# A change to a kernel

A Trainium2 kernel in Tile for eight cores. Each change is traced through the code before it is run; then its result is given, and at the end why.

## The inputs

From the reference program:

~~~python
D_MODEL = 1024
BATCH = 1
SEQ = 512
DEPTH = 2
CTX_LEN = 256
GRID_W = 64
HEAD_DIM = 64
NA_HEADS = 8
NA_WIDTH = NA_HEADS * HEAD_DIM
NA_KH = 8
NA_KW = 16
LRU_WIDTH = D_MODEL // 2
LRU_BLOCKS = 8
LRU_BLOCK_DIM = LRU_WIDTH // LRU_BLOCKS
LRU_C = 8.0
CONV_W = 4
SWA_Q_HEADS = 8
SWA_KV_HEADS = 2
SWA_Q_WIDTH = SWA_Q_HEADS * HEAD_DIM
SWA_KV_WIDTH = SWA_KV_HEADS * HEAD_DIM
SWA_WINDOW = 128
SWA_BLOCK = 128
ROPE_BASE = 10000.0
D_FF = 4 * D_MODEL
NORM_EPS = 1e-6
MASK_VALUE = -1e30
IN_SIZES = (NA_WIDTH, NA_WIDTH, NA_WIDTH, LRU_WIDTH, LRU_WIDTH, SWA_Q_WIDTH, SWA_KV_WIDTH, SWA_KV_WIDTH, D_MODEL, D_MODEL, D_MODEL)
IN_SPLITS = tuple(sum(IN_SIZES[:i + 1]) for i in range(len(IN_SIZES) - 1))
IN_WIDTH = sum(IN_SIZES)
BRANCH_SIZES = (NA_WIDTH, LRU_WIDTH, SWA_Q_WIDTH)
BRANCH_SPLITS = (NA_WIDTH, NA_WIDTH + LRU_WIDTH)
MIX_WIDTH = sum(BRANCH_SIZES)
kernel_name = 'hybrid_natten_rglru_swa_prefix_dit'
_drawn_inputs = setup_float32
def setup_float32(seed: int = 0) -> dict:
    key = jax.random.key(0)
    ks = jax.random.split(key, 24)
    f32 = jnp.float32
    L = DEPTH
    def nrm(k, shape, s):
        return s * jax.random.normal(k, shape, f32)
    u = jax.random.uniform(ks[16], (L, 2, LRU_WIDTH), f32, 0.9, 0.999)
    a0 = u ** (1.0 / LRU_C)
    lru_lambda = jnp.log(a0) - jnp.log1p(-a0)
    return {
        'x': nrm(ks[0], (BATCH, SEQ, D_MODEL), 1.0),
        'c': nrm(ks[1], (BATCH, D_MODEL), 1.0),
        'ctx': nrm(ks[2], (BATCH, CTX_LEN, D_MODEL), 1.0),
        'c_ctx': nrm(ks[3], (D_MODEL,), 1.0),
        'w_mod': nrm(ks[4], (L, D_MODEL, 6 * D_MODEL), 0.5 * D_MODEL ** -0.5),
        'b_mod': nrm(ks[5], (L, 6 * D_MODEL), 0.02),
        'norm1_g': 1.0 + nrm(ks[6], (L, D_MODEL), 0.05),
        'norm2_g': 1.0 + nrm(ks[7], (L, D_MODEL), 0.05),
        'w_in': nrm(ks[8], (L, D_MODEL, IN_WIDTH), D_MODEL ** -0.5),
        'na_rpb': nrm(ks[9], (L, NA_HEADS, 2 * NA_KH - 1, 2 * NA_KW - 1), 0.1),
        'conv_w': nrm(ks[10], (L, CONV_W, LRU_WIDTH), CONV_W ** -0.5),
        'conv_b': nrm(ks[11], (L, LRU_WIDTH), 0.01),
        'lru_wa': nrm(ks[12], (L, 2, LRU_BLOCKS, LRU_BLOCK_DIM, LRU_BLOCK_DIM), LRU_BLOCK_DIM ** -0.5),
        'lru_ba': nrm(ks[13], (L, 2, LRU_WIDTH), 0.01),
        'lru_wx': nrm(ks[14], (L, 2, LRU_BLOCKS, LRU_BLOCK_DIM, LRU_BLOCK_DIM), LRU_BLOCK_DIM ** -0.5),
        'lru_bx': nrm(ks[15], (L, 2, LRU_WIDTH), 0.01),
        'lru_lambda': lru_lambda,
        'swa_sink': nrm(ks[17], (L, SWA_Q_HEADS), 0.5),
        'w_branch': nrm(ks[18], (L, MIX_WIDTH, D_MODEL), NA_WIDTH ** -0.5),
        'w_out': nrm(ks[19], (L, D_MODEL, D_MODEL), D_MODEL ** -0.5),
        'w_ff1': nrm(ks[20], (L, D_MODEL, D_FF), D_MODEL ** -0.5),
        'w_ff2': nrm(ks[21], (L, D_FF, D_MODEL), D_FF ** -0.5),
        'final_g': 1.0 + nrm(ks[22], (D_MODEL,), 0.05),
    }
def setup_float32(seed=0):
    import zlib
    import numpy as np
    out = dict(_drawn_inputs(seed))
    spreads = {}
    factors = {'na_rpb': 35.434, 'conv_b': 3.243, 'lru_ba': 64.0, 'lru_bx': 38.828, 'swa_sink': 64.0}
    for name, (base, spread) in spreads.items():
        noise = np.random.default_rng([zlib.crc32(name.encode()), seed]).standard_normal(out[name].shape)
        drawn = base * np.exp(spread * noise) if base else spread * noise
        out[name] = jnp.asarray(drawn.astype(out[name].dtype))
    for name, factor in factors.items():
        out[name] = (out[name] * factor).astype(out[name].dtype)
    return out
def setup_inputs():
    return {k: jnp.asarray(v).astype(jnp.bfloat16) for k, v in setup_float32(0).items()}
~~~

## The kernel

This version passes the check below. Parts that the changes do not touch are left out, as marked.

~~~python
import numpy as np
import ml_dtypes
import concourse.bass as bass
from concourse import mybir
AF = mybir.ActivationFunctionType
OP = mybir.AluOpType
BF = mybir.dt.bfloat16
F32 = mybir.dt.float32
PS = bass.MemoryType.PSUM
G8 = [list(range(8))]
RANKS = ("core_a", "core_b", "hbm")
NEG = -1e30
# ... lines 13 to 20 stand in the diff
        "lru_wa": (None, None, RANKS, None, None),
        "lru_ba": (None, None, RANKS),
        "lru_wx": (None, None, RANKS, None, None),
        "lru_bx": (None, None, RANKS),
        "lru_lambda": (None, None, RANKS),
        "swa_sink": (None, RANKS),
        "w_branch": (None, None, RANKS),
        "w_ff1": (None, None, RANKS),
        "w_ff2": (None, RANKS, None),
    }
def _tables():
# ... lines 32 to 40 left out
    for v, b in enumerate((0, 1, 3)):
        for p in range(128):
            qc = 16 * b + p // 8
            st = min(max(qc - 8, 0), 48)
# ... lines 45 to 52 left out
    row, col = (t // 64).astype(np.float32), (t % 64).astype(np.float32)
# ... lines 54 to 62 left out
def kernel(tc, ins, outs):
    nc = tc.nc
    V, A, P, T = nc.vector, nc.scalar, nc.gpsimd, nc.tensor
    tb_np, tf_np = _tables()
    tb_d = nc.inline_tensor(tb_np, name="tabs_b")
    tf_d = nc.inline_tensor(tf_np, name="tabs_f")
    import contextlib
# ... lines 70 to 112 stand in the diff
        def after(dmas, ins_):
            for d in dmas:
                tc.add_manual_dep(d.ins, ins_.ins.name, SYNC, reason="load after")
        pid = nc.sync.partition_id()
        kvo = nc.sync.snap((pid // 4) * 64)
        o64 = nc.sync.snap(pid * 64)
        o128 = nc.sync.snap(pid * 128)
        SRC = [(2560, o64, 64), (3072, kvo, 64), (0, o64, 64), (512, o64, 64), (1024, o64, 64), (3200, kvo, 64),
               (1536, o64, 64), (2048, o64, 64), (3328, o128, 128), (4352, o128, 128), (5376, o128, 128)]
        def load_win(l):
            win[l] = cp.tile([128, 8, 896], BF, name=f"win{l}", tag="win")
            w = ins["w_in"][l].rearrange("(k p) f -> p k f", p=128)
            col = [sum(n for _, _, n in SRC[:i]) for i in range(len(SRC))]
            ds = []
            for i in (6, 7, 0, 1, 2, 3, 4, 5, 8, 9, 10):
                base, off, n = SRC[i]
                ds.append(nc.sync.dma_start(out=win[l][:, :, col[i]:col[i] + n], in_=w[:, :, bass.ds(off + base, n)]))
            return ds
        def load_rest(l):
            wbr[l] = cp.tile([128, 3, 4, 128], BF, name=f"wbr{l}", tag="wbr")
            wout[l] = cp.tile([128, 8, 1024], BF, name=f"wout{l}", tag="wA")
            wf1[l] = cp.tile([128, 8, 512], BF, name=f"wf1{l}", tag="wf1")
            wf2[l] = cp.tile([128, 4, 1024], BF, name=f"wf2{l}", tag="wf2")
            ds = []
            dma = lambda **k: ds.append(nc.sync.dma_start(**k))
            dma(out=wbr[l][:], in_=ins["w_branch"][l].rearrange("(g p c) n -> p g c n", p=128, c=4))
            for i in range(4):
                dma(out=wout[l][:, 2 * i:2 * i + 2, :],
                                  in_=ins["w_out"][l].rearrange("(k p) f -> p k f", p=128)[:, 2 * i:2 * i + 2, :])
            for i in range(2):
                dma(out=wf1[l][:, 4 * i:4 * i + 4, :],
                                  in_=ins["w_ff1"][l].rearrange("(k p) f -> p k f", p=128)[:, 4 * i:4 * i + 4, :])
            for i in range(2):
                dma(out=wf2[l][:, 2 * i:2 * i + 2, :],
                                  in_=ins["w_ff2"][l].rearrange("(k p) f -> p k f", p=128)[:, 2 * i:2 * i + 2, :])
# ... lines 148 to 154 stand in the diff
            dma(out=rows2[8:10, 0:64], in_=ins["conv_b"][:])
            dma(out=rows2[8:10, 64:128], in_=ins["conv_b"][:])
            dma(out=rows2[10:12, :], in_=ins["lru_ba"].rearrange("l d c -> l (d c)"))
            dma(out=rows2[12:14, :], in_=ins["lru_bx"].rearrange("l d c -> l (d c)"))
            dma(out=rows2[14:16, :], in_=ins["lru_lambda"].rearrange("l d c -> l (d c)"))
            for i, nm in enumerate(("lru_wa", "lru_wx")):
                dma(out=wlru[:, i, :, :, :].rearrange("c l d e -> c (l d) e"), in_=ins[nm].rearrange("l d n c e -> c (l d n) e"))
# ... lines 162 to 167 stand in the diff
                    dma(out=raw[qr:128:8, l, :, :], in_=src)
        rows2 = cp.tile([40, 128], BF, name="rows2")
        V.memset(rows2[:], 0.0)
        sink_row = cp.tile([1, 2], BF, name="sink_row")
        padr = cp.tile([15, 2, 64], BF, name="padr")
        pad_d = nc.dram_tensor("pad_d", [15, 2, 64], BF)
        raw = cp.tile([128, 2, 8, 32], BF, name="raw")
        idb = tb[:, 0:128]
        idf = cp.tile([128, 128], F32, name="idf")
        V.tensor_copy(out=idf[:], in_=idb)
        ones = cp.tile([128, 128], BF, name="ones")
        V.memset(ones[:], 1.0)
        om = cp.tile([128, 1], BF, name="om")
# ... lines 181 to 200 stand in the diff
        NA_ = 8 * NT
        xT = {}
        for s in "cab":
            pt = ptt.tile([128, 8, NT], BF, name="xt", tag="ptt")
            for k in range(8):
                T.transpose(pt[:, k, :], xin[s][:, k * 128:(k + 1) * 128], idb[0:NT, 0:NT])
            xT[s] = cp.tile([128, 8, NT], F32, name=f"x0{s}", tag="x" + s, bufs=2)
            V.tensor_copy(out=xT[s][:], in_=pt[:])
        modf = [cp.tile([128, 6, 8, 2], F32, name=f"modf{l}") for l in range(2)]
# ... lines 210 to 228 stand in the diff
            V.tensor_scalar(out=gh[l][:], in0=modf[l][:, 2, :, :], scalar1=0.5, scalar2=None, op0=OP.mult)
        def norm(s, x, gain, shift, name, dt=BF):
# ... lines 231 to 252 stand in the diff
        WH = {"a": 0, "b": 0, "c": 1}
        def gather_h(s, h, name):
            n = NT
            H = wk.tile([128, 8, 8, n], BF, name=name, tag="big" + s, bufs=2)
            with tc.collective(replica_groups=G8, shared_outs=[H[:]], sems=1, stream="h" + s) as cc:
                cc.remote_dma_broadcast_einops(H[:].rearrange("p r k t -> p r (k t)"), h[:].rearrange("p k t -> p (k t)"),
# ... lines 259 to 265 stand in the diff
            for v, (j0, w) in enumerate(((8, 24), (0, 32), (0, 24))):
                P.tensor_tensor(out=nb[:, v, 256:256 + 8 * w].rearrange("p (j r) -> p r j", r=8), in0=raw[:, l, :, ::-1][:, :, j0:j0 + w],
                                in1=tb[:, 384 + 32 * v + j0:384 + 32 * v + j0 + w].unsqueeze(1).to_broadcast([128, 8, w]), op=OP.add)
            return nb
        late_ins = {}
        def late_consts():
            p2 = ptt.tile([128, 40], BF, name="p2", tag="ptt")
            T.transpose(p2[:], rows2[:], idb[0:40, 0:40])
            V.tensor_copy(out=prm2[:], in_=p2[:])
            lam = prm2[:, LAM:LAM + 2]
# ... lines 276 to 302 left out
        rot = {"S": 0, "M": 0, "N": 0, "C": 0}
        def copy_out(i, out, in_):
            if i % 2:
                V.tensor_copy(out=out, in_=in_)
            else:
                A.copy(out=out, in_=in_)
        def attend(kind, sink, pieces, masks, vchunks, y_out):
# ... lines 310 to 315 left out
            col = 0
            for pc, mk in zip(pieces, masks):
# ... lines 318 to 323 left out
                m = wk.tile([128, 1], F32, name="mx", bufs=6)
                init = mx[:] if mx is not None else (sink if sink is not None else 1e30)
                V.tensor_tensor_reduce(out=buf[:, col:col + n], in0=s[:, 0:n], in1=mk, scale=-1.0, scalar=init,
                                       op0=OP.add, op1=OP.min, accum_out=m[:])
                mx = m
                col += n
            w = col + (1 if sink is not None else 0)
            pr = wk.tile([128, 642], BF, name="pr", bufs=2)
            sm = wk.tile([128, 1], F32, name="sm", bufs=4)
# ... lines 333 to 339 stand in the diff
            ptb = wk.tile([128, 5, 128], BF, name="ptb", bufs=2)
            i = 0
            while i < len(vchunks):
                j = i
                while j < len(vchunks) and vchunks[j][1] == vchunks[i][1]:
                    j += 1
                kk = vchunks[i][1]
                copy_out(rot["N"] + rot["S"] + rot["M"] + i, ptb[0:kk, i:j, :], pt[0:kk, i:j, :])
                i = j
            for i, (o, kk, v) in enumerate(vchunks):
                T.matmul(y_out, v, ptb[0:kk, i, :], start=(i == 0), stop=(i == len(vchunks) - 1))
        STR = "cab"
        HALF = {"a": 0, "b": 1}
        OFF = {"c": 0, "a": 256, "b": 512}
        def start_layer(s, l):
            h = norm(s, xT[s], g1p[l][:, :, WH[s]], modf[l][:, 0, :, WH[s]], "h1" + s)
            return gather_h(s, h, "H" + s)
        H = {}
        hops = {}
# ... lines 359 to 380 stand in the diff
                    T.matmul(p[0:m, :], win[l][:, k, c0:c0 + m], H[s][:, :, k, :], start=(k == 0), stop=(k == 7))
                return p
            xpc = wk.tile([64, 259], BF, name="xpc")
            xpl = wk.tile([64, 515], BF, name="xpl")
            for xp, n in ((xpc, 256), (xpl, 512)):
                P.memset(xp[:, 0:2], 0.0)
                P.memset(xp[:, n + 2:n + 3], 0.0)
# ... lines 388 to 402 left out
            def conv_gates(xp, o, n):
                pu = acc((128, n))
                for i in range(4):
                    T.matmul(pu[:], dw[:, l, i, :, :].rearrange("p a b -> p (a b)"), xp[:, i:i + n], start=(i == 0), stop=(i == 3))
                op = A.activation(out=u[:, o:o + n], in_=pu[:], func=AF.Identity, bias=prm2[:, CB + l:CB + 1 + l])
                for i, dst in ((0, tr), (1, ti)):
                    pg = acc((128, n))
# ... lines 410 to 415 stand in the diff
                ls = slice(256 * h_, 256 * h_ + 256) if s != "c" else None
                p = proj(s, 384)
                A.copy(out=(xpc[:, 2:258] if s == "c" else xpl[:, 2 + 256 * h_:258 + 256 * h_]), in_=p[0:64, :])
                if need_q:
                    V.tensor_copy(out=gbx[:, OFF[s]:OFF[s] + 256], in_=p[64:128, :])
                if s == "c":
                    conv_gates(xpc, 0, 256)
                p = proj(s, 0)
# ... lines 424 to 448 left out
                if s == "c":
                    A.copy(out=vTc[:], in_=p[:])
                    pv = ptt.tile([128, 2, 128], BF, name="pv", tag="ptt")
                    for i in range(2):
                        T.transpose(pv[:, i, :], vTc[:, 128 * i:128 * i + 128], idb)
                    V.tensor_copy(out=vc[:], in_=pv[:])
                else:
                    V.tensor_copy(out=vT[0:64, :].rearrange("p (c r) -> p r c", r=8)[:, 4 * h_:4 * h_ + 4, :], in_=rm(p[0:64, :]))
                    A.copy(out=vT[64:128, ls], in_=p[64:128, :])
# ... lines 458 to 463 stand in the diff
            bb = wk.tile([128, 768], BF, name="bb")
            A.activation(out=Th[:], in_=tr[:], func=AF.Tanh, bias=hc[:, 0, l:l + 1], scale=hc[:, 0, l:l + 1])
            A.activation(out=E[:], in_=tr[:], func=AF.Exp, bias=hc[:, 2, l:l + 1], scale=hc[:, 2, l:l + 1])
            A.activation(out=av[:], in_=tr[:], func=AF.Exp, bias=hc[:, 1, l:l + 1], scale=hc[:, 1, l:l + 1])
            V.scalar_tensor_tensor(out=E[:], in0=E[:], scalar=1.0, in1=Th[:], op0=OP.add, op1=OP.mult)
            V.scalar_tensor_tensor(out=bb[:], in0=ti[:], scalar=1.0, in1=u[:], op0=OP.add, op1=OP.mult)
            A.activation(out=mu[:], in_=E[:], func=AF.Sqrt, scale=0.25)
            V.tensor_tensor(out=bb[:], in0=bb[:], in1=mu[:], op=OP.mult)
# ... lines 472 to 474 left out
            V.tensor_tensor_scan(out=hh[64:128, 767:255:-1], data0=av[64:128, 767:255:-1], data1=bb[64:128, 767:255:-1],
                                 initial=hh[64:128, 0:1], op0=OP.mult, op1=OP.add)
            f0 = 256 if last else 0
            gq = wk.tile([64, 768], F32, name="gq", tag="t3", bufs=5)
            gt = wk.tile([64, 768], BF, name="gt")
            A.activation(out=gq[:, f0:], in_=gbx[:, f0:], func=AF.Square)
            P.tensor_scalar(out=gq[:, f0:], in0=gq[:, f0:], scalar1=0.044715, scalar2=1.0, op0=OP.mult, op1=OP.add)
            P.tensor_tensor(out=gq[:, f0:], in0=gq[:, f0:], in1=gbx[:, f0:], op=OP.mult)
            A.activation(out=gt[:, f0:], in_=gq[:, f0:], func=AF.Tanh, scale=0.7978845608028654)
# ... lines 484 to 492 stand in the diff
            def send_y(s, g):
                with tc.collective(replica_groups=G8, shared_outs=[Y[s][g][:]], sems=1, stream=f"y{s}{g}") as cc:
                    cc.remote_dma_broadcast_einops(Y[s][g][:], yT[s][g][:], remote_sem=cc.sems[0],
                                                   repeat="R (p g) t -> S (R p) g t", sizes={"g": 4, "p": 16})
                    cc.wait_inc(cc.sems[0], 16, acquire=[Y[s][g][:]])
            for s in streams:
# ... lines 499 to 585 stand in the diff
                    for i in range(2):
                        attend("C", None if g == 0 else nsk, [[(q[:, 128 * i:128 * i + 128], k[:], 256)]], [m1[:, 0:256]],
# ... lines 588 to 593 stand in the diff
                T.transpose(vnp[0:w, b, :], vT[0:64, c0:c0 + w], idb[0:64, 0:64])
            V.tensor_copy(out=vna[:, 1:4, :], in_=vnp[:, 1:4, :])
            V.tensor_copy(out=vna[0:64, 0, :], in_=vnp[0:64, 0, :])
            V.tensor_copy(out=vna[0:64, 4, :], in_=vnp[0:64, 4, :])
            vsp = ptt.tile([128, 4, 64], BF, name="vsp", tag="ptt")
            vsw = wk.tile([128, 4, 64], BF, name="vsw")
            for b in range(4):
                T.transpose(vsp[:, b, :], vT[64:128, 128 * b:128 * b + 128], idb[64:128, 64:128])
            V.tensor_copy(out=vsw[:], in_=vsp[:])
            py = pyy.tile([64, 512], F32, name="py", tag="py")
# ... lines 604 to 614 left out
            def swa(n, yo):
# ... lines 616 to 620 left out
                for i, bl in enumerate(range(lo, hi)):
                    vch.append((256 + 128 * i, 128, vsw[:, bl, :]))
                if n == 0:
                    attend("S", nsk, [[cx, kb(0, 2)]], [m0[:]], vch, yo)
                elif n == 3:
# ... lines 626 to 635 stand in the diff
                    n = 2 * HALF[s] + i
# ... lines 637 to 654 stand in the diff
~~~

## The check

Each version is built for the chip and then run in the instruction-level simulator with its race detector on. The run must end, and the outputs must be finite and agree with the reference within bounds. A version can fail by a data race, a semaphore race, a deadlock, NaN or inf, wrong values, a read of memory that it has not written, or a refusal by the build. The simulator fills memory that was never written with NaN and refuses most reads of bytes that still belong to an earlier tile. Tile gives a tile its slot at its first write; tiles of one tag take their slots in the order in which the code first writes them, while other ready work may be reordered; a deadlock over slots is found when the kernel is built.

## Change 1, to the kernel above

~~~diff
--- before.py
+++ after.py
@@ -13,8 +13,9 @@
 def input_shard_spec():
     return {
         "ctx": (None, RANKS, None),
-        "w_mod": (None, None, RANKS),
-        "b_mod": (None, RANKS),
+        "c": (None, RANKS),
+        "c_ctx": (RANKS,),
+        "w_mod": (None, RANKS, None),
         "na_rpb": (None, RANKS, None, None),
         "conv_w": (None, None, RANKS),
         "conv_b": (None, RANKS),
@@ -70,43 +71,40 @@
     with contextlib.ExitStack() as es:
         cp = es.enter_context(tc.tile_pool(name="const", bufs=1))
         wk = es.enter_context(tc.tile_pool(name="work", bufs=1))
-        pa = es.enter_context(tc.tile_pool(name="pa", bufs=3, space=PS))
+        pa = es.enter_context(tc.tile_pool(name="pa", bufs=2, space=PS))
+        pch = es.enter_context(tc.tile_pool(name="pch", bufs=1, space=PS))
         pss = es.enter_context(tc.tile_pool(name="pss", bufs=2, space=PS))
         ptt = es.enter_context(tc.tile_pool(name="ptt", bufs=2, space=PS))
         pyy = es.enter_context(tc.tile_pool(name="pyy", bufs=1, space=PS))
+        chain = pch.tile([128, 512], F32, name="chain")
+        STAT = {"c": 256, "a": 320, "b": 384}
         def acc(shape=(128, 512), dt=F32):
             return pa.tile(list(shape), dt, name="acc", tag="acc")
+        r1 = lambda ap: ap.rearrange("(k p) -> k p", p=128)
+        cT = cp.tile([128, 2], BF, name="cT")
+        nc.sync.dma_start(out=cT[:, 0:1], in_=ins["c"][0].rearrange("(p o) -> p o", o=1))
+        nc.sync.dma_start(out=cT[:, 1:2], in_=ins["c_ctx"].rearrange("(p o) -> p o", o=1))
+        wmod = [cp.tile([128, 6144], BF, name=f"wmod{l}", tag="wmod") for l in range(1)] + [None]
+        def load_wmod(l, a, b):
+            if wmod[l] is None:
+                wmod[l] = cp.tile([128, 6144], BF, name=f"wmod{l}", tag="wmod")
+            return nc.sync.dma_start(out=wmod[l][:, a:b], in_=ins["w_mod"][l][:, a:b])
+        load_wmod(0, 0, 2048)
+        xin = {s: wk.tile([32, 1024], BF, name="xin" + s, tag="big" + s, bufs=2) for s in "cab"}
+        tb = cp.tile([128, 736], BF, name="tb")
+        rows = cp.tile([112, 128], BF, name="rows")
+        nc.scalar.dma_start(out=tb[:], in_=tb_d[:])
+        nc.sync.dma_start(out=xin["c"][:], in_=ins["ctx"][0])
+        nc.scalar.dma_start(out=rows[0:96, :], in_=ins["b_mod"].rearrange("l (j p) -> (l j) p", p=128))
+        nc.scalar.dma_start(out=rows[96:112, :], in_=ins["norm1_g"].rearrange("l (k p) -> (l k) p", p=128))
+        o32 = nc.sync.snap(nc.sync.partition_id() * 32)
+        nc.sync.dma_start(out=xin["a"][:], in_=ins["x"][0, bass.ds(o32, 32), :])
+        nc.sync.dma_start(out=xin["b"][:], in_=ins["x"][0, bass.ds(o32 + 256, 32), :])
         warm = cp.tile([1, 1], F32, name="warm")
         V.memset(warm[:], 0.0)
         A.activation(out=warm[:], in_=warm[:], func=AF.Tanh)
-        rows = cp.tile([96, 128], BF, name="rows")
-        V.memset(rows[:], 0.0)
-        r1 = lambda ap: ap.rearrange("(k p) -> k p", p=128)
-        nc.sync.dma_start(out=rows[0:8, :], in_=ins["c"][0].rearrange("(k p) -> k p", p=128))
-        nc.sync.dma_start(out=rows[8:16, :], in_=r1(ins["c_ctx"]))
-        xin = {s: wk.tile([32, 1024], BF, name="xin" + s, tag="big" + s, bufs=2) for s in "cab"}
-        tb = cp.tile([128, 736], BF, name="tb")
-        o32 = nc.scalar.snap(nc.scalar.partition_id() * 32)
-        nc.scalar.dma_start(out=xin["c"][:], in_=ins["ctx"][0])
-        nc.scalar.dma_start(out=tb[:], in_=tb_d[:])
-        nc.scalar.dma_start(out=xin["a"][:], in_=ins["x"][0, bass.ds(o32, 32), :])
-        nc.scalar.dma_start(out=xin["b"][:], in_=ins["x"][0, bass.ds(o32 + 256, 32), :])
-        wmod = [None, None]
-        def load_wmod(l, n=4):
-            wmod[l] = cp.tile([128, 8, 768], BF, name=f"wmod{l}", tag="wA")
-            ds = []
-            for i in range(n):
-                s = 8 // n
-                ds.append(nc.sync.dma_start(
-                    out=wmod[l][:, i * s:(i + 1) * s, :],
-                    in_=ins["w_mod"][l].rearrange("(k p) f -> p k f", p=128)[:, i * s:(i + 1) * s, :]))
-            return ds
-        load_wmod(0)
-        nc.scalar.dma_start(out=rows[68:80, :], in_=ins["b_mod"].rearrange("l (j p) -> (l j) p", p=128))
-        nc.scalar.dma_start(out=rows[16:32, :], in_=ins["norm1_g"].rearrange("l (k p) -> (l k) p", p=128))
         pad = cp.tile([15, 2, 64], BF, name="pad")
         V.memset(pad[:], 0.0)
-        nc.scalar.dma_start(out=pad[:, :, 16:47], in_=ins["na_rpb"].rearrange("l n r c -> r (l n) c"))
         win, wbr, wout, wf1, wf2 = [None] * 2, [None] * 2, [None] * 2, [None] * 2, [None] * 2
         wlru = cp.tile([64, 2, 2, 2, 64], BF, name="wlru")
         SYNC = mybir.DependencyInfo(mybir.DependencyClass.Sync, mybir.DependencyReason.DATA)
@@ -148,7 +146,7 @@
             return ds
         ld_win0 = load_win(0)
         tf = cp.tile([128, 1024], F32, name="tf")
-        late = [nc.sync.dma_start(out=tf[:], in_=tf_d[:])]
+        late = []
         def small_loads():
             dma = lambda **k: late.append(nc.sync.dma_start(**k))
             dma(out=rows2[0:8, 0:64], in_=ins["conv_w"].rearrange("l i c -> (l i) c"))
@@ -162,6 +160,8 @@
             dma(out=sink_row[:], in_=ins["swa_sink"].rearrange("l n -> n l"))
             dma(out=rows2[16:32, :], in_=ins["norm2_g"].rearrange("l (k p) -> (l k) p", p=128))
             dma(out=rows2[32:40, :], in_=r1(ins["final_g"]))
+        def raw_loads():
+            dma = lambda **k: late.append(nc.sync.dma_start(**k))
             for l in range(2):
                 for qr in range(8):
                     src = bass.AP(pad_d, ((7 - qr) * 2 + l) * 64 + 9, [[1, 16], [128, 8], [1, 32]])
@@ -181,20 +181,17 @@
         V.memset(om[:], 1.0 / 1024)
         mhalf = cp.tile([64, 1], F32, name="mhalf")
         P.memset(mhalf[:], -0.5)
-        p0 = ptt.tile([128, 16], BF, name="p0", tag="ptt")
-        T.transpose(p0[:], rows[0:16, :], idb[0:16, 0:16])
-        cT = cp.tile([128, 16], F32, name="cT")
-        V.tensor_copy(out=cT[:], in_=p0[:])
-        cth = cp.tile([128, 16], F32, name="cth")
+        cth = cp.tile([128, 2], F32, name="cth")
         A.activation(out=cth[:], in_=cT[:], func=AF.Tanh, scale=0.5)
-        c1 = cp.tile([128, 16], F32, name="c1")
-        V.scalar_tensor_tensor(out=c1[:], in0=cth[:], scalar=1.0, in1=cT[:], op0=OP.add, op1=OP.mult)
-        condT = cp.tile([128, 8, 2], BF, name="condT")
-        V.tensor_scalar(out=condT[:], in0=c1[:].rearrange("p (w k) -> p k w", w=2), scalar1=0.5, scalar2=None, op0=OP.mult)
-        p1 = ptt.tile([128, 96], BF, name="p1", tag="ptt")
-        T.transpose(p1[:], rows[:], idb[0:96, 0:96])
-        prm = cp.tile([128, 96], F32, name="prm")
-        V.tensor_copy(out=prm[:], in_=p1[:])
+        condT = cp.tile([128, 2], BF, name="condT")
+        V.scalar_tensor_tensor(out=condT[:], in0=cth[:], scalar=1.0, in1=cT[:], op0=OP.add, op1=OP.mult)
+        nc.scalar.dma_start(out=pad[:, :, 16:47], in_=ins["na_rpb"].rearrange("l n r c -> r (l n) c"))
+        p1 = ptt.tile([128, 112], BF, name="p1", tag="ptt")
+        T.transpose(p1[:], rows[:], idb[0:112, 0:112])
+        prm = cp.tile([128, 16], F32, name="prm")
+        b8 = cp.tile([128, 96], F32, name="b8")
+        V.tensor_scalar(out=b8[:], in0=p1[:, 0:96], scalar1=0.125, scalar2=None, op0=OP.mult)
+        V.tensor_copy(out=prm[:], in_=p1[:, 96:112])
         prm2 = cp.tile([128, 40], F32, name="prm2")
         NG2, FG, CW, CB, HB, LAM = 16, 32, 0, 8, 10, 14
         NT = 32
@@ -210,19 +207,23 @@
         g1p = [cp.tile([128, 8, 2], F32, name=f"g1p{l}") for l in range(2)]
         g2p = [cp.tile([128, 8, 2], F32, name=f"g2p{l}") for l in range(2)]
         gh = [cp.tile([128, 8, 2], F32, name=f"gh{l}") for l in range(2)]
-        def modulation(l):
-            pm = acc((128, 6, 2))
-            for j in range(6):
-                for k in range(8):
-                    T.matmul(pm[:, j, :], wmod[l][:, k, j * 128:(j + 1) * 128], condT[:, k, :], start=(k == 0), stop=(k == 7))
-            ms = cp.tile([128, 6, 2], F32, name=f"ms{l}")
-            V.tensor_tensor(out=ms[:], in0=pm[:], in1=prm[:, 68 + 6 * l:74 + 6 * l].unsqueeze(2).to_broadcast([128, 6, 2]), op=OP.add)
-            flat = modf[l][:].rearrange("p i k w -> p (i k w)").rearrange("p (r f) -> p r f", r=8)
-            with tc.collective(replica_groups=G8, shared_outs=[modf[l][:]], sems=1, stream="m") as cc:
-                cc.remote_dma_broadcast_einops(flat, ms[:].rearrange("p j w -> p (j w)"), remote_sem=cc.sems[0], repeat="R p f -> S p R f")
-                cc.wait_inc(cc.sems[0], 16, acquire=[modf[l][:]])
-            V.scalar_tensor_tensor(out=g1p[l][:], in0=modf[l][:, 1, :, :], scalar=1.0,
-                                   in1=prm[:, 16 + 8 * l:24 + 8 * l].unsqueeze(2).to_broadcast([128, 8, 2]), op0=OP.add, op1=OP.mult)
+        def modulation(l, i0, i1):
+            j0, n = 8 * i0, 8 * (i1 - i0)
+            pm = acc((128, 48, 2))
+            for j in range(n):
+                T.matmul(pm[:, j, :], wmod[l][:, (j0 + j) * 128:(j0 + j + 1) * 128], condT[:], start=True, stop=True)
+            ms = cp.tile([128, 48, 2], F32, name=f"ms{l}{i0}", tag="ms")
+            V.scalar_tensor_tensor(out=ms[:, 0:n, :], in0=pm[:, 0:n, :], scalar=0.5,
+                                   in1=b8[:, 48 * l + j0:48 * l + j0 + n].unsqueeze(2).to_broadcast([128, n, 2]), op0=OP.mult, op1=OP.add)
+            mall = cp.tile([128, 8, 2 * n], F32, name=f"mall{l}{i0}", tag="mall")
+            with tc.collective(replica_groups=G8, shared_outs=[mall[:]], sems=1, stream="m") as cc:
+                cc.remote_dma_broadcast_einops(mall[:], ms[:, 0:n, :].rearrange("p j w -> p (j w)"), remote_sem=cc.sems[0], repeat="R p f -> S p R f")
+                cc.wait_inc(cc.sems[0], 16, acquire=[mall[:]])
+            V.tensor_reduce(out=modf[l][:, i0:i1, :, :].rearrange("p i k w -> p (i k w)"), in_=mall[:].rearrange("p r f -> p f r"),
+                            axis=mybir.AxisListType.X, op=OP.add)
+            if i0 == 0:
+                V.scalar_tensor_tensor(out=g1p[l][:], in0=modf[l][:, 1, :, :], scalar=1.0,
+                                       in1=prm[:, 8 * l:8 + 8 * l].unsqueeze(2).to_broadcast([128, 8, 2]), op0=OP.add, op1=OP.mult)
         def modulation2(l):
             V.scalar_tensor_tensor(out=g2p[l][:], in0=modf[l][:, 4, :, :], scalar=1.0,
                                    in1=prm2[:, NG2 + 8 * l:NG2 + 8 + 8 * l].unsqueeze(2).to_broadcast([128, 8, 2]), op0=OP.add, op1=OP.mult)
@@ -231,22 +232,22 @@
             n = NT
             sq = wk.tile([128, 8, n], BF, name="sq" + s)
             A.activation(out=sq[:], in_=x[:], func=AF.Square)
-            st = acc((n, 1))
+            st = chain[0:n, STAT[s]:STAT[s] + 1]
             for k in range(8):
-                T.matmul(st[:], sq[:, k, :], om[:], start=(k == 0), stop=(k == 7))
+                T.matmul(st, sq[:, k, :], om[:], start=(k == 0), stop=(k == 7))
             ms = wk.tile([n, 1], F32, name="ms" + s)
-            V.tensor_scalar(out=ms[:], in0=st[:], scalar1=1e-6, scalar2=None, op0=OP.add)
+            V.tensor_scalar(out=ms[:], in0=st, scalar1=1e-6, scalar2=None, op0=OP.add)
             rs = wk.tile([n, 1], F32, name="rs" + s)
             P.tensor_tensor(out=rs[:], in0=ms[:], in1=mhalf[0:n, :], op=OP.pow)
-            bc = acc((128, n))
-            T.matmul(bc[:], rs[:].to_broadcast([n, 128]), idf[0:n, 0:n], start=True, stop=True)
+            bc = chain[:, STAT[s] + 32:STAT[s] + 64]
+            T.matmul(bc, rs[:].to_broadcast([n, 128]), idf[0:n, 0:n], start=True, stop=True)
             xg = wk.tile([128, 8, n], F32, name="xg" + s, tag="fx" + s)
             V.tensor_tensor(out=xg[:], in0=x[:], in1=gain.unsqueeze(2).to_broadcast([128, 8, n]), op=OP.mult)
             h = wk.tile([128, 8, n], dt, name=name, tag="h" + s)
             if shift is None:
-                V.tensor_tensor(out=h[:], in0=xg[:], in1=bc[:].unsqueeze(1).to_broadcast([128, 8, n]), op=OP.mult)
+                V.tensor_tensor(out=h[:], in0=xg[:], in1=bc.unsqueeze(1).to_broadcast([128, 8, n]), op=OP.mult)
                 return h
-            V.tensor_tensor(out=xg[:], in0=xg[:], in1=bc[:].unsqueeze(1).to_broadcast([128, 8, n]), op=OP.mult)
+            V.tensor_tensor(out=xg[:], in0=xg[:], in1=bc.unsqueeze(1).to_broadcast([128, 8, n]), op=OP.mult)
             hlast[0] = V.tensor_tensor(out=h[:], in0=xg[:], in1=shift.unsqueeze(2).to_broadcast([128, 8, n]), op=OP.add)
             return h
         hlast = [None]
@@ -259,7 +260,7 @@
                                                remote_sem=cc.sems[0], repeat="R p f -> S p R f")
                 cc.wait_inc(cc.sems[0], 16, acquire=[H[:]])
             return H
-        modulation(0)
+        modulation(0, 0, 2)
         def na_bias(l):
             nb = cp.tile([128, 3, 512], BF, name=f"nab{l}", tag="nab")
             P.memset(nb[:, :, 0:256], 0.0)
@@ -333,7 +334,10 @@
             A.activation(out=pr[:, 0:w], in_=buf[:, 0:w], func=AF.Exp, bias=mx[:], scale=-1.0, accum_out=sm[:])
             ri = wk.tile([128, 1], F32, name="ri", bufs=4)
             V.reciprocal(out=ri[:], in_=sm[:])
-            V.tensor_scalar(out=pr[:, 0:col], in0=pr[:, 0:col], scalar1=ri[:], scalar2=None, op0=OP.mult)
+            if sum(rot.values()) % 2:
+                P.tensor_tensor(out=pr[:, 0:col], in0=pr[:, 0:col], in1=ri[:].to_broadcast([128, col]), op=OP.mult)
+            else:
+                V.tensor_scalar(out=pr[:, 0:col], in0=pr[:, 0:col], scalar1=ri[:], scalar2=None, op0=OP.mult)
             pt = ptt.tile([128, 5, 128], BF, name="pt", tag="ptt")
             for i, (o, kk, _) in enumerate(vchunks):
                 T.transpose(pt[0:kk, i, :], pr[:, o:o + kk], idb)
@@ -359,22 +363,20 @@
         for s in STR:
             H[s] = start_layer(s, 0)
             hops[s] = hlast[0]
-        after(ld_win0[4:6], hops["c"])
-        after(ld_win0[6:8], hops["a"])
-        after(ld_win0[8:], hops["b"])
+        after(ld_win0[8:], hops["c"])
         V.tensor_copy(out=padr[:], in_=pad[:, :, ::-1])
         nc.sync.dma_start(out=pad_d[:], in_=padr[:])
+        nc.sync.dma_start(out=tf[:], in_=tf_d[:])
         small_loads()
         hc, hb, dw, nsink, m1, m0 = late_consts()
-        load_wmod(1)
-        modulation(1)
+        load_wmod(0, 2048, 6144)
+        ldr0 = load_rest(0)
+        raw_loads()
         modulation2(0)
         cm_ = lambda t, h: t[:].rearrange("p (c r) -> p r c", r=8)[:, 4 * h:4 * h + 4, :]
         CH = [(0, 64), (64, 128), (192, 128), (320, 128), (448, 64)]
         for l in range(2):
             last = l == 1
-            if l == 0:
-                load_rest(0)
             def proj(s, c0, m=128):
                 p = acc((128, NA_))
                 for k in range(8):
@@ -410,6 +412,92 @@
                     T.matmul(pg[:], wlru[:, i, l, :, :].rearrange("p a b -> p (a b)"), u[0:64, o:o + n], start=True, stop=True)
                     A.activation(out=dst[:, o:o + n], in_=pg[:], func=AF.Tanh, bias=hb[:, 2 * i + l:2 * i + l + 1], scale=0.5)
                 return op
+            streams = "ab" if last else "cab"
+            yT = {s: [wk.tile([64, NA_], BF, name=f"y{g}{s}") for g in range(3)] for s in streams}
+            Y = {s: [wk.tile([128, 4, NA_], BF, name=f"Y{g}{s}") for g in range(3)] for s in streams}
+            tg, pr3, M, xn = {}, {}, {}, {}
+            def gates(s):
+                for g in (1, 0, 2):
+                    p = proj(s, 512 + 128 * g)
+                    tg[s, g] = wk.tile([128, NA_], BF, name=f"tg{g}{s}", tag="tg" + s, bufs=3)
+                    A.activation(out=tg[s, g][:], in_=p[:], func=AF.Tanh, scale=0.5)
+            def merge(s):
+                ts = []
+                for g in (1, 0, 2):
+                    p = acc((128, NA_))
+                    for c in range(4):
+                        T.matmul(p[:], wbr[l][:, g, c, :], Y[s][g][:, c, :], start=(c == 0), stop=(c == 3))
+                    t_ = wk.tile([128, NA_], BF, name=f"pb{g}{s}", tag="pb" + s, bufs=3)
+                    V.scalar_tensor_tensor(out=t_[:], in0=tg[s, g][:], scalar=1.0, in1=p[:], op0=OP.add, op1=OP.mult)
+                    ts.append(t_)
+                V.tensor_tensor(out=ts[0][:], in0=ts[0][:], in1=ts[1][:], op=OP.add)
+                V.tensor_tensor(out=ts[0][:], in0=ts[0][:], in1=ts[2][:], op=OP.add)
+                M[s] = wk.tile([128, 8, NT], BF, name="M" + s)
+                with tc.collective(replica_groups=G8, shared_outs=[M[s][:]], sems=1, stream="q" + s) as cc:
+                    cc.remote_dma_broadcast_einops(M[s][:], ts[0][:], remote_sem=cc.sems[0], rearrange="R p (S t) -> S p R t", sizes={"t": NT})
+                    cc.wait_inc(cc.sems[0], 16, acquire=[M[s][:]])
+            def residual(s, po, gate, x, name):
+                t2 = wk.tile([128, 8, NT], F32, name="t2" + s, tag="fx" + s)
+                V.tensor_tensor(out=t2[:], in0=po, in1=gate.unsqueeze(2).to_broadcast([128, 8, NT]), op=OP.mult)
+                out = cp.tile([128, 8, NT], F32, name=name, tag="x" + s, bufs=2)
+                V.tensor_tensor(out=out[:], in0=x[:], in1=t2[:], op=OP.add)
+                return out
+            def outproj(s):
+                po = chain[:, 0:256].rearrange("p (c t) -> p c t", c=8)
+                for c in range(8):
+                    for k in range(8):
+                        T.matmul(po[:, c, :], wout[l][:, k, 128 * c:128 * c + 128], M[s][:, k, :], start=(k == 0), stop=(k == 7))
+                xn[s] = residual(s, po, gh[l][:, :, WH[s]], xT[s], f"xa{l}{s}")
+                h = norm(s, xn[s], g2p[l][:, :, WH[s]], modf[l][:, 3, :, WH[s]], "h2" + s)
+                H[s] = gather_h(s, h, "G" + s)
+            rcv = {}
+            relu1 = []
+            def ffn(s):
+                act = []
+                for f in range(2):
+                    p = acc((128, 2, NA_))
+                    for e in range(2):
+                        for k in range(8):
+                            T.matmul(p[:, e, :], wf1[l][:, k, 256 * f + 128 * e:256 * f + 128 * e + 128], H[s][:, :, k, :], start=(k == 0), stop=(k == 7))
+                    rl = wk.tile([128, 2, NA_], BF, name="rl" + s, tag="rl", bufs=2)
+                    relu1.append(A.activation(out=rl[:], in_=p[:], func=AF.Relu))
+                    a_ = wk.tile([128, 2, NA_], BF, name=f"act{f}{s}", tag="act", bufs=4)
+                    V.tensor_tensor(out=a_[:], in0=rl[:], in1=rl[:], op=OP.mult)
+                    act.append(a_)
+                snd = wk.tile([128, 8, 8, NT], BF, name="snd" + s, tag="big" + s, bufs=2)
+                for c in range(0, 8, 2):
+                    p = acc((128, 2, NA_))
+                    for e in range(2):
+                        for f in range(4):
+                            T.matmul(p[:, e, :], wf2[l][:, f, 128 * (c + e):128 * (c + e) + 128], act[f // 2][:, f % 2, :], start=(f == 0), stop=(f == 3))
+                    copy_out(c // 2, snd[:, :, c:c + 2, :].rearrange("p r c t -> p c r t"), p[:].rearrange("p c (r t) -> p c r t", r=8))
+                rcv[s] = wk.tile([128, 8, 8, NT], BF, name="rcv" + s, tag="big" + s, bufs=2)
+                with tc.collective(replica_groups=G8, shared_outs=[rcv[s][:]], sems=1, stream="f" + s) as cc:
+                    cc.remote_dma_broadcast_einops(rcv[s][:].rearrange("p r c t -> p r (c t)"), snd[:].rearrange("p r c t -> p r (c t)"),
+                                                   remote_sem=cc.sems[0], rearrange="R p S f -> S p R f")
+                    cc.wait_inc(cc.sems[0], 16, acquire=[rcv[s][:]])
+            def ffn_sum(s):
+                po = chain[:, 0:256].rearrange("p (c t) -> p c t", c=8)
+                for r in range(8):
+                    T.matmul(chain[:, 0:256], idb, rcv[s][:, r, :, :].rearrange("p c t -> p (c t)"), start=(r == 0), stop=(r == 7))
+                xT[s] = residual(s, po, modf[l][:, 5, :, WH[s]], xn[s], f"xb{l}{s}")
+                if not last:
+                    H[s] = start_layer(s, 1)
+                else:
+                    output(s)
+            def output(s):
+                h = norm(s, xT[s], prm2[:, FG:FG + 8], None, "hf" + s)
+                pf = ptt.tile([NT, 8, 128], BF, name="pf", tag="ptt")
+                for k in range(8):
+                    T.transpose(pf[:, k, :], h[:, k, :], idb)
+                of = wk.tile([NT, 1024], BF, name="of" + s, tag="big" + s, bufs=2)
+                V.tensor_copy(out=of[:], in_=pf[:].rearrange("p k f -> p (k f)"))
+                oa = cp.tile([NT, 8, 1024], BF, name="oa" + s, tag="wA")
+                with tc.collective(replica_groups=G8, shared_outs=[oa[:]], sems=1, stream="o" + s) as cc:
+                    cc.remote_dma_broadcast_einops(oa[:], of[:], remote_sem=cc.sems[0], repeat="R p f -> S p R f")
+                    cc.wait_inc(cc.sems[0], 16, acquire=[oa[:]])
+                o = 256 * HALF[s]
+                nc.sync.dma_start(out=outs[0][0, o:o + 256, :].rearrange("(r p) f -> p r f", r=8), in_=oa[:])
             for s in STR:
                 need_q = s != "c" or not last
                 h_ = HALF.get(s)
@@ -458,6 +546,12 @@
             uop = conv_gates(xpl, 256, 512)
             if last:
                 after(load_rest(1), uop)
+            else:
+                gates("c")
+                modulation(0, 2, 6)
+                modulation2(0)
+                load_wmod(1, 0, 6144)
+                ldw1 = load_win(1)
             t3 = lambda nm: wk.tile([128, 768], F32, name=nm, tag="t3", bufs=5)
             E, Th, av = t3("E"), t3("Th"), t3("av")
             mu = wk.tile([128, 768], BF, name="mu")
@@ -484,9 +578,6 @@
             V.scalar_tensor_tensor(out=gt[:, f0:], in0=gt[:, f0:], scalar=1.0, in1=gbx[:, f0:], op0=OP.add, op1=OP.mult)
             hs = wk.tile([64, 768], F32, name="hs", tag="t3", bufs=5)
             V.tensor_tensor(out=hs[:, f0:], in0=hh[0:64, f0:], in1=hh[64:128, f0:], op=OP.add)
-            streams = "ab" if last else "cab"
-            yT = {s: [wk.tile([64, NA_], BF, name=f"y{g}{s}") for g in range(3)] for s in streams}
-            Y = {s: [wk.tile([128, 4, NA_], BF, name=f"Y{g}{s}") for g in range(3)] for s in streams}
             for s in streams:
                 V.scalar_tensor_tensor(out=yT[s][1][:], in0=hs[:, OFF[s]:OFF[s] + NA_], scalar=0.5,
                                        in1=gt[:, OFF[s]:OFF[s] + NA_], op0=OP.mult, op1=OP.mult)
@@ -499,87 +590,6 @@
                 send_y(s, 1)
             nab = na_bias(l)
             nsk = nsink[:, l:l + 1]
-            tg, pr3, M, xn = {}, {}, {}, {}
-            def gates(s):
-                for g in (1, 0, 2):
-                    p = proj(s, 512 + 128 * g)
-                    tg[s, g] = wk.tile([128, NA_], BF, name=f"tg{g}{s}", tag="tg" + s, bufs=4)
-                    A.activation(out=tg[s, g][:], in_=p[:], func=AF.Tanh, scale=0.5)
-            def merge(s):
-                ts = []
-                for g in (1, 0, 2):
-                    p = acc((128, NA_))
-                    for c in range(4):
-                        T.matmul(p[:], wbr[l][:, g, c, :], Y[s][g][:, c, :], start=(c == 0), stop=(c == 3))
-                    t_ = wk.tile([128, NA_], BF, name=f"pb{g}{s}", tag="pb" + s, bufs=3)
-                    V.scalar_tensor_tensor(out=t_[:], in0=tg[s, g][:], scalar=1.0, in1=p[:], op0=OP.add, op1=OP.mult)
-                    ts.append(t_)
-                V.tensor_tensor(out=ts[0][:], in0=ts[0][:], in1=ts[1][:], op=OP.add)
-                V.tensor_tensor(out=ts[0][:], in0=ts[0][:], in1=ts[2][:], op=OP.add)
-                M[s] = wk.tile([128, 8, NT], BF, name="M" + s)
-                with tc.collective(replica_groups=G8, shared_outs=[M[s][:]], sems=1, stream="q" + s) as cc:
-                    cc.remote_dma_broadcast_einops(M[s][:], ts[0][:], remote_sem=cc.sems[0], rearrange="R p (S t) -> S p R t", sizes={"t": NT})
-                    cc.wait_inc(cc.sems[0], 16, acquire=[M[s][:]])
-            def residual(s, po, gate, x, name):
-                t2 = wk.tile([128, 8, NT], F32, name="t2" + s, tag="fx" + s)
-                V.tensor_tensor(out=t2[:], in0=po[:], in1=gate.unsqueeze(2).to_broadcast([128, 8, NT]), op=OP.mult)
-                out = cp.tile([128, 8, NT], F32, name=name, tag="x" + s, bufs=2)
-                V.tensor_tensor(out=out[:], in0=x[:], in1=t2[:], op=OP.add)
-                return out
-            def outproj(s):
-                po = acc((128, 8, NT))
-                for c in range(8):
-                    for k in range(8):
-                        T.matmul(po[:, c, :], wout[l][:, k, 128 * c:128 * c + 128], M[s][:, k, :], start=(k == 0), stop=(k == 7))
-                xn[s] = residual(s, po, gh[l][:, :, WH[s]], xT[s], f"xa{l}{s}")
-                h = norm(s, xn[s], g2p[l][:, :, WH[s]], modf[l][:, 3, :, WH[s]], "h2" + s)
-                H[s] = gather_h(s, h, "G" + s)
-            rcv = {}
-            relu1 = []
-            def ffn(s):
-                act = []
-                for f in range(4):
-                    p = acc((128, NA_))
-                    for k in range(8):
-                        T.matmul(p[:], wf1[l][:, k, 128 * f:128 * f + 128], H[s][:, :, k, :], start=(k == 0), stop=(k == 7))
-                    rl = wk.tile([128, NA_], BF, name="rl" + s, tag="pb" + s, bufs=3)
-                    relu1.append(A.activation(out=rl[:], in_=p[:], func=AF.Relu))
-                    a_ = wk.tile([128, NA_], BF, name=f"act{f}{s}", tag="tg" + s, bufs=4)
-                    V.tensor_tensor(out=a_[:], in0=rl[:], in1=rl[:], op=OP.mult)
-                    act.append(a_)
-                snd = wk.tile([128, 8, 8, NT], BF, name="snd" + s, tag="big" + s, bufs=2)
-                for c in range(8):
-                    p = acc((128, NA_))
-                    for f in range(4):
-                        T.matmul(p[:], wf2[l][:, f, 128 * c:128 * c + 128], act[f][:], start=(f == 0), stop=(f == 3))
-                    copy_out(c, snd[:, :, c, :], p[:].rearrange("p (r t) -> p r t", r=8))
-                rcv[s] = wk.tile([128, 8, 8, NT], BF, name="rcv" + s, tag="big" + s, bufs=2)
-                with tc.collective(replica_groups=G8, shared_outs=[rcv[s][:]], sems=1, stream="f" + s) as cc:
-                    cc.remote_dma_broadcast_einops(rcv[s][:].rearrange("p r c t -> p r (c t)"), snd[:].rearrange("p r c t -> p r (c t)"),
-                                                   remote_sem=cc.sems[0], rearrange="R p S f -> S p R f")
-                    cc.wait_inc(cc.sems[0], 16, acquire=[rcv[s][:]])
-            def ffn_sum(s):
-                po = acc((128, 8, NT))
-                for r in range(8):
-                    T.matmul(po[:].rearrange("p c t -> p (c t)"), idb, rcv[s][:, r, :, :].rearrange("p c t -> p (c t)"), start=(r == 0), stop=(r == 7))
-                xT[s] = residual(s, po, modf[l][:, 5, :, WH[s]], xn[s], f"xb{l}{s}")
-                if not last:
-                    H[s] = start_layer(s, 1)
-                else:
-                    output(s)
-            def output(s):
-                h = norm(s, xT[s], prm2[:, FG:FG + 8], None, "hf" + s)
-                pf = ptt.tile([NT, 8, 128], BF, name="pf", tag="ptt")
-                for k in range(8):
-                    T.transpose(pf[:, k, :], h[:, k, :], idb)
-                of = wk.tile([NT, 1024], BF, name="of" + s, tag="big" + s, bufs=2)
-                V.tensor_copy(out=of[:], in_=pf[:].rearrange("p k f -> p (k f)"))
-                oa = wk.tile([NT, 8, 1024], BF, name="oa", bufs=1)
-                with tc.collective(replica_groups=G8, shared_outs=[oa[:]], sems=1, stream="o" + s) as cc:
-                    cc.remote_dma_broadcast_einops(oa[:], of[:], remote_sem=cc.sems[0], repeat="R p f -> S p R f")
-                    cc.wait_inc(cc.sems[0], 16, acquire=[oa[:]])
-                o = 256 * HALF[s]
-                nc.sync.dma_start(out=outs[0][0, o:o + 256, :].rearrange("(r p) f -> p r f", r=8), in_=oa[:])
             if not last:
                 for g, q, k, v0 in ((0, qaC, kaC, 0), (2, qsC, ksC, 64)):
                     py = pyy.tile([64, 512], F32, name="py", tag="py")
@@ -588,6 +598,8 @@
                                [(0, 128, vc[:, 0, v0:v0 + 64]), (128, 128, vc[:, 1, v0:v0 + 64])], py[:, 128 * i:128 * i + 128])
                     V.tensor_copy(out=yT["c"][g][:], in_=py[:, 0:256])
                     send_y("c", g)
+                merge("c")
+                outproj("c")
             vnp = ptt.tile([128, 5, 64], BF, name="vnp", tag="ptt")
             vna = wk.tile([128, 5, 64], BF, name="vna")
             for b, (c0, w) in enumerate(CH):
@@ -626,10 +638,6 @@
                     attend("S", nsk, [[cx, kb(2, 4)]], [m1[:]], vch, yo)
                 else:
                     attend("M", nsk, [[cx, kb(n - 1, n + 1)], [kb(n + 1, n + 2)]], [m1[:], m0[:, 384:512]], vch, yo)
-            if not last:
-                gates("c")
-                merge("c")
-                outproj("c")
             py = pyy.tile([64, 512], F32, name="py", tag="py")
             for s in "ab":
                 for i in range(2):
@@ -637,18 +645,15 @@
                     swa(n, py[:, 128 * n:128 * n + 128])
                 copy_out(HALF[s], yT[s][2][:], py[:, 256 * HALF[s]:256 * HALF[s] + 256])
                 send_y(s, 2)
+            for s in "ab":
                 gates(s)
+            if not last:
+                modulation(1, 0, 6)
+                modulation2(1)
             merge("a")
-            if not last:
-                ffn("c")
+            merge("b")
             outproj("a")
-            merge("b")
             outproj("b")
-            ffn("a")
-            if not last:
-                after(load_win(1), relu1[0])
-                modulation2(1)
-                ffn_sum("c")
-            ffn("b")
-            ffn_sum("a")
-            ffn_sum("b")
+            for s in streams:
+                ffn(s)
+                ffn_sum(s)
~~~

### Trace

1. Hunks in order.
   - Shard spec: `c` and `c_ctx` become sharded, `w_mod` is sharded by rows, and `b_mod` is whole.
   - Pools: `pa` goes from 3 to 2 bufs, and a new pool `pch` holds `chain`, with columns fixed by `STAT`.
   - Start-up: `cT` is loaded directly, `wmod` gets its own tag and is 6144 wide, `rows` grows to 112, and the `xin` loads move to the sync queue.
   - Loads: `late` starts empty, `raw_loads` is split off, and the `tf` load moves.
   - Conditioning: new `cth`, `condT`, `b8`, `prm`.
   - `modulation(l, i0, i1)` makes partial sums through `ms`, `mall` and a reduce into `modf[l][:, i0:i1]`.
   - `norm` uses `chain` columns.
   - `attend`: half of the scalings move to the Pool engine.
   - Before the loop: `load_wmod(0, 2048, 6144)`, `load_rest(0)`, `raw_loads()`.
   - In the loop: helpers move up, `ffn` works on pairs, `oa` takes tag `wA`, and `gates("c")`, `modulation(0, 2, 6)`, `modulation2(0)`, `load_wmod(1, ...)` and `load_win(1)` come after `conv_gates`. The tail is reordered.

2. PSUM banks: 2 + 1 + 2 + 2 + 1 = 8, the chip's count. `chain` is 512 fp32, one bank. `acc((128, 2, NA_))` with 256 columns is 2 × 256 × 4 = 2048 bytes, one bank. `pm` is 96 fp32. All fit.

3. Does the shared `chain` bank lose partial sums? The Trainium skill's PSUM page says that a `first_mm` clears the bits of the whole 2 KiB bank on the written quadrants. In `outproj`, the group for `c` runs k = 0..7 before c + 1 opens. In `norm`, eight `st` matmuls close before the `bc` matmul. No two groups are open at once in code order, all lie in one tile and bank, and TensorE completes matmuls in program order. Data outside the new output survives the clearing of bits. The columns are apart: po 0:256, c 256 and 288:320, a 320 and 352:384, b 384 and 416:448. This holds provided the scheduler keeps writes to that one bank in code order; the printed code adds nothing against it.

4. Modulation arithmetic. `condT` = (tanh(c/2) + 1)·c, which is twice silu(c). `ms` = 0.5·pm + b8, with b8 = b/8, and the sum over r = 8 restores b and the full contraction. `w_mod` rows 1024/8 = 128 match `cT`'s 128 elements, and both are cut by RANKS. Column j = 8i + k agrees with the flattening `p (i k w)` of `modf`. For (0, 0, 2): j0 = 0, n = 16, columns 0:2048, loaded by `load_wmod(0, 0, 2048)`. For (0, 2, 6): j0 = 16, n = 32, last column (16 + 32)·128 = 6144. For (1, 0, 6): n = 48, b8 columns 48:96. `rows` has every row written: 0:96 and 96:112. The identity slice is 112 × 112. The values are right.

5. Who writes `modf[0]` before each reader? `modulation(0, 0, 2)` runs before the loop and writes `modf[0][:, 0:2, :, :]` only. `start_layer(s, 0)` reads `modf[l][:, 0, ...]` and `g1p`, which comes from index 1. Both are covered.

   The next reader is the unchanged context line after `raw_loads()`:
   `modulation2(0)`.
   Its body reads `in0=modf[l][:, 4, :, :]` for `g2p` and `in0=modf[l][:, 2, :, :]` for `gh`. The old text made this safe because the old `modulation(0)` filled all six indices. Now indices 2 to 5 come only from `modulation(0, 2, 6)`, which stands inside the `l == 0` pass after `uop = conv_gates(xpl, 256, 512)`.

   `load_wmod(0, 2048, 6144)` before the call fills the weight tile, not `modf`. No memset of `modf` is printed: it is created by `cp.tile(...)` with nothing after it.

6. Could scheduling put the write first? The later reduce writes what the earlier `modulation2(0)` reads, so the recorded relation is write after read: the read goes first. No earlier write of indices 2..5 exists to wait on. The tile already has its slot through the write of indices 0:2, so the read is a legal request to the builder, and it finds bytes 2·16·4 = 128 to 191 and 256 to 319 per partition unwritten, which the simulator holds as NaN.

7. Does the second call heal it? The second `modulation2(0)` after `modulation(0, 2, 6)` rewrites `g2p[0]` and `gh[0]` before `outproj("c")` reads them, so the outputs would carry correct values. The early instructions still execute, though, and read memory never written. The check names that as a failure by itself.

8. Anything at the build that would come before? `win1` has its first write in `load_win(1)` while `gates("a")` and `gates("b")` still read `win0` later in code. The slot is freed only after these gates. The gates need `H[s]`, `win0` and three `tg` slots, which are all written with no sync load behind `load_win(1)` among their printed sources, so no cycle appears. `load_wmod(1, ...)` waits for the matmuls of `modulation(0, 2, 6)`, whose weights were queued earlier.

9. Tag `wA`: wout0, wout1, oa for a, oa for b. `oaa` needs `outproj` of layer 1 done, which precedes `ffn`; `oab` needs the output DMA of a. There is no cycle. For "big" + s the order begins xin, H, G, snd, rcv, with two slots, and each earlier tile's readers precede in code (`gates("c")` before `outproj("c")`, the gates of a and b before `ffn`).

10. New operands. The Pool `tensor_tensor` on `pr` and the broadcast `ri` is wholly in SBUF, so the ban on PSUM for that engine is kept. `tensor_reduce` runs over the free axis. The merged `copy_out` moves matching [2, 8, 32] views. SBUF grows by `wmod` 12288, `mall` 3072, `rl` 2048 and `act` 4096, and shrinks by `oa` 16384 and some `tg`: a few KiB net. The total cannot be formed, because parts are left out.

11. Weighing. The bank sharing, the `win` slot and the space total leave small doubts. The certain fault on every schedule is the leftover `modulation2(0)` before the loop, reading `modf[0]` indices 4 and 2 before any write. It might be reported as NaN on the way, since the fill is NaN and `g2p` takes it on, but the read itself comes first. The forecast is a failure on a read of unwritten memory.

Verdict before the run: it reads memory that it has not written, or goes out of bounds (chance of passing: 8 in 100).

### Result

The version read memory that it had not written, or went out of bounds.

~~~text
concourse.bass_interp.WorkerFailure: Worker process crashed during simulation: 1 (exit code 1), 2 (exit code 1), 3 (exit code 1), 5 (exit code 1), 7 (exit code 1), 8 (exit code 1)
Worker 1 raised RuntimeError: Attempt to read data for sbuf tensor modf0_213 (id: 34) accessed memory that's uninitialized
(The other workers' errors are in this exception's `raised`, and on stderr.)
~~~

## Trying a fix

Step 5 found it: the tensor modf0_213 that worker 1 names is `modf[0]`, read at indices 4 and 2 by the `modulation2(0)` before the loop. The repair drops that leftover call; the one after `modulation(0, 2, 6)` supplies both results, and `modulation2(1)` already follows its writer.

~~~diff
--- before.py
+++ after.py
@@ -373,5 +373,4 @@
         ldr0 = load_rest(0)
         raw_loads()
-        modulation2(0)
         cm_ = lambda t, h: t[:].rearrange("p (c r) -> p r c", r=8)[:, 4 * h:4 * h + 4, :]
         CH = [(0, 64), (64, 128), (192, 128), (320, 128), (448, 64)]
~~~

The remaining `modulation2(0)` follows the writes of indices 2 to 5 and precedes `outproj("c")`, the first reader of `gh[0]` and `g2p[0]`. The patch adds no tile, and the failing version already got through the build, so space and slots should hold. What the stop may have hidden is a fault in the shared `chain` bank, the reused `mall` slot or the Pool scaling. Nothing printed shows one, so a pass is likely. Chance of passing: 79 in 100.

The patched version passed the check.

The run confirms that the early call was the fault, and that the call kept in the layer loop is enough for the check; the patched version was not run on a chip. The patch cures the fault: it removes the read itself and adds no order. It gives up nothing of the change. By the code, another cure would move `modulation(0, 2, 6)` before the early call, at the price of its later placement; that was not run. The hunks passed together, so none is proven alone.

## Why change 1 failed

The deciding rule is the check's own: a VectorE read of memory that was never written fails, even when its result is overwritten before anyone uses it. Before the change the same call stood in the same place. The old `modulation(0)` protected it by broadcasting all six indices into `modf[0]` beforehand.

On a chip the early call would compute from leftover bytes. By the code, the second call overwrites both tiles before `outproj` first reads them, so only the checker objects; not run.

The trace in hindsight. Step 5 decided it: "Now indices 2 to 5 come only from `modulation(0, 2, 6)`". Steps 6 and 7 hold as well, on the order of the two accesses and on the second call's rewrite; the failing run stopped before it gave any values.

Step 10 left the space total open, since parts are left out, and step 8 rested on printed sources. The patched version, which differs by one deleted line, settles for the check the doubts about `chain`, the `win` and `wA` slots and space; it settles nothing about the chip. No second fault showed.

To carry over. When a producer that filled a whole tile is split into ranges issued at different places, list the indices each part writes and check every reader left between them, including unchanged lines.
